# A change to a kernel

A Trainium2 kernel in Tile for eight cores. Each change is traced through the code before it is run; then its result is given, and at the end why.

## The inputs

From the reference program:

~~~python
D_MODEL = 1024
BATCH = 1
SEQ = 1024
DEPTH = 1
D_MIX = 2 * D_MODEL
SSD_WIDTH = D_MIX // 2
SSD_HEAD_DIM = 64
SSD_HEADS = SSD_WIDTH // SSD_HEAD_DIM
SSD_GROUPS = 2
SSD_HPG = SSD_HEADS // SSD_GROUPS
SSD_STATE = 128
CONV_WIDTH = 4
RET_WIDTH = D_MIX - SSD_WIDTH
RET_HEADS = 8
RET_V_DIM = RET_WIDTH // RET_HEADS
RET_QK_DIM = RET_V_DIM // 2
CHUNK = 128
D_FF = -(-8 * D_MODEL // (3 * 256)) * 256
ROPE_BASE = 10000.0
EPS = 1e-6
DT_MIN = 0.001
DT_MAX = 0.1
BC_WIDTH = SSD_GROUPS * SSD_STATE
CONV_CH = SSD_WIDTH + 2 * BC_WIDTH
QK_WIDTH = RET_HEADS * RET_QK_DIM
PROJ_SIZES = [SSD_WIDTH, CONV_CH, SSD_HEADS, QK_WIDTH, QK_WIDTH, RET_WIDTH, RET_WIDTH]
PROJ_SPLITS = [int(s) for s in np.cumsum(PROJ_SIZES)[:-1]]
D_PROJ = sum(PROJ_SIZES)
kernel_name = "hybrid_ssd_retention_parallel_heads"
_first_inputs = setup_float32
_narrow_inputs = setup_float32
~~~

The reference program's inputs, by name, type and shape, before any split over the cores:

~~~text
x: bfloat16 [1, 1024, 1024]
norm1_w: bfloat16 [1, 1024]
w_in: bfloat16 [1, 1024, 5648]
conv_w: bfloat16 [1, 4, 1536]
conv_b: bfloat16 [1, 1536]
dt_bias: bfloat16 [1, 16]
a_log: bfloat16 [1, 16]
d_skip: bfloat16 [1, 16]
ssd_norm_w: bfloat16 [1, 1024]
ret_norm_w: bfloat16 [1, 1024]
w_out: bfloat16 [1, 2048, 1024]
norm2_w: bfloat16 [1, 1024]
w_gate: bfloat16 [1, 1024, 2816]
w_up: bfloat16 [1, 1024, 2816]
w_down: bfloat16 [1, 2816, 1024]
final_norm_w: bfloat16 [1024]
~~~

## The kernel

This version passes the check below.

~~~python
import math
import numpy as np
import ml_dtypes
import concourse.bass as bass
import concourse.tile as tile
from concourse import mybir
from concourse.kernels.custom_comms.mesh import (
    tile_mesh_allgather_device,
    tile_mesh_alltoall_device,
)
from concourse.libnrt import (
    PhysicalAddress,
    get_dma_mask_from_physical,
    logical_to_physical_core_id,
)
from contextlib import ExitStack
BF = mybir.dt.bfloat16
F32 = mybir.dt.float32
ACT = mybir.ActivationFunctionType
ALU = mybir.AluOpType
GROUPS = [list(range(8))]
D = 1024
S = 1024
FF = 2816
EPS = 1e-6
NPRE = 5
def input_shard_spec():
    return {}
def _bf(a):
    return np.ascontiguousarray(np.asarray(a, dtype=np.float32).astype(ml_dtypes.bfloat16))
def _constants():
    f = np.float32
    c = {}
    c["ident"] = _bf(np.eye(128))
    perm = np.zeros((128, 128), f)
    for b in (0, 64):
        for m in range(32):
            perm[b + m + 32, b + m] = -1.0
            perm[b + m, b + m + 32] = 1.0
    c["perm"] = _bf(perm)
    half = 32
    inv = (10000.0 ** (-np.arange(half, dtype=np.float64) / half))
    ang = np.arange(S, dtype=np.float64)[None, :] * inv[:, None]
    cos = np.tile(np.cos(ang), (4, 1))
    sin = np.tile(np.sin(ang), (4, 1))
    cos[64:] *= 0.125
    sin[64:] *= 0.125
    c["cos"] = _bf(cos)
    c["sin"] = _bf(sin)
    lg = np.log1p(-np.exp2(-5.0 - np.arange(8, dtype=np.float64)))
    pos = np.arange(128, dtype=np.float64)
    diff = pos[None, :] - pos[:, None]
    mask = np.where(diff[None] >= 0, np.exp(np.maximum(diff, 0)[None] * lg[:, None, None]), 0.0)
    qd = np.exp((pos + 1)[None, :] * lg[:, None])
    qdb = np.broadcast_to(qd[:, None, :], (8, 128, 128))
    c["rethead"] = _bf(np.concatenate([mask, qdb], axis=2).reshape(1024, 256))
    kd = np.exp((127 - pos)[None, :] * lg[:, None])
    cd = np.broadcast_to(np.exp(128 * lg)[:, None], (8, 128))
    c["retsc"] = np.ascontiguousarray(np.stack([kd, cd], axis=2).astype(f).reshape(1024, 2))
    c["tri"] = np.where(diff >= 0, 1.0, 0.0).astype(f)
    sel = np.zeros((96, 32), f)
    for r in range(96):
        if r % 32 < 16:
            sel[r, r % 32] = 1.0
            sel[r, 16 + r % 32] = -1.0
    c["sel"] = _bf(sel)
    return c
def kernel(tc, ins, outs):
    nc = tc.nc
    pid = nc.partition_id()
    cst = {k: nc.inline_tensor(v, name="c_" + k) for k, v in _constants().items()}
    x_d = ins["x"][0]
    win = ins["w_in"][0].rearrange("(k p) n -> p k n", p=128)
    blk = pid // 2
    half = pid % 2
    grp = pid // 4
    es = ExitStack()
    with es:
        es.enter_context(nc.allow_non_contiguous_dma(reason="params"))
        wp = es.enter_context(tc.tile_pool(name="wp", bufs=1))
        fp = es.enter_context(tc.tile_pool(name="ffw", bufs=NPRE))
        ps = es.enter_context(tc.tile_pool(name="ps", bufs=6, space=bass.MemoryType.PSUM))
        pt = es.enter_context(tc.tile_pool(name="pt", bufs=2, space=bass.MemoryType.PSUM))
        sb = es.enter_context(tc.tile_pool(name="sb", bufs=1))
        rot = es.enter_context(tc.tile_pool(name="rot", bufs=2))
        es.enter_context(tc.manual_schedule())
        def T(shape, dt, name, tag=None):
            return sb.tile(shape, dt, name=name, tag=tag or name)
        def pst(name="p"):
            return ps.tile([128, 512], F32, name=name, tag="p")
        def ptt(name="t"):
            return pt.tile([128, 1024], BF, name=name, tag="t")
        def warm(n):
            p = pt.tile([128, 512], F32, name="warm", tag="t")
            for i in range(n):
                nc.tensor.matmul(p[:], ones[:], ones[:].unsqueeze(1).broadcast_to([128, 4, 128]), start=True, stop=True)
        def load_w(eng, w, off, n, o=0):
            eng.dma_start(w[:, :, o : o + n], win[:, :, bass.ds(off, n)])
        def table(eng, name, shape, dt, src):
            t = T(shape, dt, name)
            eng.dma_start(t[:], src)
            return t
        def col(name):
            return ins[name].rearrange("a c -> c a")
        def lane(name):
            return ins[name][0].rearrange("(k p) -> p k", p=128)
        hTh = [T([128, 9, 2, 128], BF, f"hT{i}") for i in range(4)]
        cc1 = ExitStack()
        cc = cc1.enter_context(tc.collective(replica_groups=GROUPS, shared_outs=[t[:] for t in hTh], sems=4))
        mhalf = T([128, 1], F32, "mhalf")
        nc.gpsimd.memset(mhalf[:], -0.5)
        wbc = T([128, 8, 128], BF, "wbc")
        wx = T([128, 8, 128], BF, "wx")
        wv = T([128, 8, 130], BF, "wv")
        wqk = T([128, 8, 128], BF, "wqk")
        wz = T([128, 8, 128], BF, "wz")
        wg_ = T([128, 8, 128], BF, "wgr")
        xo = table(nc.sync, "xo", [128, D], BF, x_d[bass.ds(pid * 128, 128), :])
        n1 = table(nc.sync, "n1", [128, 8], BF, lane("norm1_w"))
        ident = table(nc.sync, "ident", [128, 128], BF, cst["ident"][:, :])
        load_w(nc.sync, wbc, blk * 128 + 2048, 128)
        load_w(nc.sync, wv, pid * 128 + 3600, 128)
        cw = T([128, 2, 4], BF, "cw")
        cb = T([128, 2], BF, "cb")
        cwd = ins["conv_w"][0].rearrange("k c -> c k")
        for i, off, eng in ((1, blk * 128 + 1024, nc.gpsimd), (0, pid * 128, nc.sync)):
            eng.dma_start(cw[:, i, :], cwd[bass.ds(off, 128), :])
            eng.dma_start(cb[:, i : i + 1], col("conv_b")[bass.ds(off, 128), :])
        def gate(t):
            nc.vector.memset(t, 0.0)
        nc.scalar.preload_act_table_set("silu_and_others")
        epst = T([128, 1], F32, "epst")
        nc.vector.memset(epst[:], EPS)
        ones = T([128, 128], BF, "ones")
        nc.vector.memset(ones[:], 1.0)
        onesf = T([128, 128], F32, "onesf")
        nc.vector.memset(onesf[:], 1.0)
        for i in range(4):
            nc.vector.memset(hTh[i][:, 0, :, 125:128], 0.0)
        def rms_pow(ss):
            ms = rot.tile([128, 1], F32, name="ms")
            nc.vector.tensor_scalar(ms[:], ss[:, 0:1], ss[:, 1:2], EPS, op0=ALU.add, op1=ALU.add)
            r = rot.tile([128, 1], F32, name="r")
            nc.gpsimd.tensor_tensor(r[:], ms[:], mhalf[:], op=ALU.pow)
            return r
        def sq_act(src, ss):
            junk = rot.tile([128, 512], BF, name="junk")
            nc.scalar.activation(junk[:, 0 : src.shape[-1]], src, ACT.Square, scale=1.0 / 32, accum_out=ss)
        def sq_dve(src, ss):
            junk = rot.tile([128, 512], BF, name="junk2", tag="ta")
            nc.vector.scalar_tensor_tensor(junk[:], src, 1.0 / D, src, op0=ALU.mult, op1=ALU.mult, accum_out=ss)
        warm(11)
        ss = rot.tile([128, 2], F32, name="ss")
        sq_act(xo[:, 0:512], ss[:, 0:1])
        sq_dve(xo[:, 512:1024], ss[:, 1:2])
        r = rms_pow(ss)
        xn = T([128, D], BF, "xn", "L")
        nc.vector.tensor_scalar(xn[:, 0:512], xo[:, 0:512], r[:], None, op0=ALU.mult)
        nc.vector.tensor_scalar(xn[:, 512:1024], xo[:, 512:1024], r[:], None, op0=ALU.mult)
        hown = [T([128, 4, 128], BF, f"hown{i}") for i in range(2)]
        waits = []
        for i in range(4):
            p = ptt()
            for k in range(2):
                ch = i * 2 + k
                nc.tensor.transpose(p[:, k * 128 : (k + 1) * 128], xn[:, ch * 128 : (ch + 1) * 128], ident[:])
            if i == 1:
                gate(wv[0:1, 0, 128:129])
                load_w(nc.sync, wv, pid * 2 + 2560, 2, 128)
            k0 = (i % 2) * 2
            own = hown[i // 2][:, k0 : k0 + 2, :]
            nc.vector.tensor_tensor(
                own,
                p[:, 0:256].rearrange("p (k t) -> p k t", k=2),
                n1[:, i * 2 : i * 2 + 2].unsqueeze(2).broadcast_to([128, 2, 128]),
                op=ALU.mult,
            )
            dst = hTh[i][:, 1:9]
            inc = cc.remote_dma_broadcast_einops(
                dst.rearrange("p r k t -> p r (k t)"),
                own.rearrange("p k t -> p (k t)"),
                remote_sem=cc.sems[i],
                repeat="R p f -> S p R f",
            )
            waits.append((cc.sems[i], inc, hTh[i][:]))
        for sem, inc, dst in waits:
            cc.wait_inc(sem, inc, acquire=[dst])
        cc1.close()
        warm(10)
        cwf = T([128, 2, 4], F32, "cwf")
        nc.vector.tensor_copy(cwf[:], cw[:])
        cbf = T([128, 2], F32, "cbf")
        nc.vector.tensor_copy(cbf[:], cb[:])
        dg = T([128, 2, 4, 128], BF, "dg")
        for i in (1, 0):
            for k in range(4):
                nc.vector.tensor_scalar(dg[:, i, k, :], ident[:], cwf[:, i, k : k + 1], None, op0=ALU.mult)
        vm = T([128, 8], F32, "vm")
        nc.vector.tensor_reduce(vm[:], wv[:, :, 0:128], axis=mybir.AxisListType.X, op=ALU.add)
        nc.vector.tensor_scalar(vm[:], vm[:], 1.0 / 128, None, op0=ALU.mult)
        for k in range(8):
            nc.vector.tensor_scalar(wv[:, k, 0:128], wv[:, k, 0:128], vm[:, k : k + 1], None, op0=ALU.subtract)
        gate(wqk[0:1, 0, 0:1])
        load_w(nc.sync, wqk, pid * 64 + 2576, 64)
        load_w(nc.sync, wqk, pid * 64 + 3088, 64, 64)
        dtb = table(nc.sync, "dtb", [128, 2], BF, ins["dt_bias"][0:1, bass.ds(pid * 2, 2)].broadcast_to([128, 2]))
        alog = table(nc.sync, "alog", [128, 2], BF, ins["a_log"][0:1, bass.ds(pid * 2, 2)].broadcast_to([128, 2]))
        dsk = T([128, 1], BF, "dsk")
        for h in range(2):
            nc.sync.dma_start(
                dsk[h * 64 : (h + 1) * 64, :], col("d_skip")[bass.ds(pid * 2 + h, 1), :].broadcast_to([64, 1])
            )
        perm = table(nc.sync, "perm", [128, 128], BF, cst["perm"][:, :])
        cosT = table(nc.sync, "cosT", [128, S], BF, cst["cos"][:, :])
        sinT = table(nc.sync, "sinT", [128, S], BF, cst["sin"][:, :])
        tri = table(nc.sync, "tri", [128, 128], F32, cst["tri"][:, :])
        sel = table(nc.sync, "sel", [96, 32], BF, cst["sel"][:, :])
        rh = table(nc.sync, "rh", [128, 256], BF, cst["rethead"][bass.ds(pid * 128, 128), :])
        rs = table(nc.sync, "rs", [128, 2], F32, cst["retsc"][bass.ds(pid * 128, 128), :])
        load_w(nc.sync, wx, pid * 128 + 1024, 128)
        def htok(k, lo, n):
            return hTh[k // 2][:, 1 + lo : 1 + lo + n, k % 2, :]
        def proj(w, hf):
            p = pst()
            for k in range(8):
                nc.tensor.matmul(p[:], w[:, k, :], htok(k, hf * 4, 4), start=(k == 0), stop=(k == 7))
            return p
        ubc = T([128, 3 + 512], BF, "ubc")
        v = T([128, 8, 128], BF, "v")
        dtr = T([128, 8, 2], F32, "dtr")
        pm = pst()
        ph = pst()
        pvs = [pst() for c in range(4)]
        for kk in (range(0, 2), range(2, 4), range(4, 6), range(6, 8)):
            for k in kk:
                nc.tensor.matmul(
                    pm[:], wbc[:, k, :], hTh[k // 2][:, bass.ds(half * 4 + 1, 4), k % 2, :], start=(k == 0), stop=(k == 7)
                )
            for k in kk:
                nc.tensor.matmul(
                    ph[:, 0:3], wbc[:, k, :], hTh[k // 2][:, bass.ds(half * 4, 1), k % 2, 125:128], start=(k == 0), stop=(k == 7)
                )
            for c in range(4):
                for k in kk:
                    nc.tensor.matmul(pvs[c][:, 0:130], htok(k, c, 1), wv[:, k, :], start=(k == 0), stop=(k == 7))
        nc.vector.tensor_copy(ubc[:, 3:], pm[:])
        nc.vector.tensor_copy(ubc[:, 0:3], ph[:, 0:3])
        for c in range(4):
            nc.scalar.copy(v[:, c, :], pvs[c][:, 0:128])
            nc.vector.tensor_copy(dtr[:, c, :], pvs[c][:, 128:130])
        def vproj(c):
            p = pst()
            for j in range(2):
                for k in range(8):
                    nc.tensor.matmul(
                        p[:, j * 130 : (j + 1) * 130], htok(k, c + j, 1), wv[:, k, :], start=(k == 0), stop=(k == 7)
                    )
            pv = p[:, 0:260].rearrange("p (j n) -> p j n", j=2)
            nc.scalar.copy(v[:, c : c + 2, :], pv[:, :, 0:128])
            nc.vector.tensor_copy(dtr[:, c : c + 2, :], pv[:, :, 128:130])
        bco = T([128, 512], BF, "bco")
        p = pst()
        for k in range(4):
            nc.tensor.matmul(p[:], dg[:, 1, k, :], ubc[:, k : k + 512], start=(k == 0), stop=(k == 3))
        nc.scalar.activation(bco[:], p[:], ACT.Silu, bias=cbf[:, 1:2])
        ebc = T([128, 8, 512], BF, "ebc")
        tile_mesh_allgather_device(tc, ebc[:], bco[:], "R p f -> S p R f", replica_groups=GROUPS)
        vproj(4)
        vproj(6)
        gate(wz[0:1, 0, 0:1])
        load_w(nc.sync, wz, pid * 128, 128)
        load_w(nc.sync, wg_, pid * 128 + 4624, 128)
        rnw = table(nc.sync, "rnw", [128, 1], BF, col("ret_norm_w")[bass.ds(pid * 128, 128), :])
        snw = table(nc.sync, "snw", [128, 8], BF, lane("ssd_norm_w"))
        n2 = table(nc.sync, "n2", [128, 8], BF, lane("norm2_w"))
        fnw = table(nc.sync, "fnw", [128, D], BF, ins["final_norm_w"][:].unsqueeze(0).broadcast_to([128, D]))
        wo = wp.tile([128, 16, D], BF, name="wo")
        wod = ins["w_out"][0].rearrange("(k p) n -> p k n", p=128)
        wgd = ins["w_gate"][0].rearrange("(k p) n -> p k n", p=128)
        wud = ins["w_up"][0].rearrange("(k p) n -> p k n", p=128)
        wdd = ins["w_down"][0].rearrange("(k p) n -> p k n", p=128)
        fw = {}
        def ffn_loads(g, tags=None):
            if tags:
                fg = T([128, 8, 256], BF, f"fg{g}", tags[0])[:]
                fu = T([128, 8, 256], BF, f"fu{g}", tags[1])[:]
                fd = T([128, 2, D], BF, f"fd{g}", tags[2])[:]
            else:
                fg = fp.tile([128, 8, 256], BF, name="fg")[:]
                fu = fp.tile([128, 8, 256], BF, name="fu")[:]
                fd = fp.tile([128, 2, D], BF, name="fd")[:]
            fw[g] = (fg, fu, fd)
            return [
                (fg, wgd[:, :, g * 256 : (g + 1) * 256]),
                (fu, wud[:, :, g * 256 : (g + 1) * 256]),
                (fd, wdd[:, 2 * g : 2 * g + 2, :]),
            ]
        pending = [(wo[:, k : k + 4, :], wod[:, k : k + 4, :]) for k in (0, 4, 8, 12)]
        for g in range(NPRE):
            pending += ffn_loads(g)
        def release(n):
            todo = pending[:n]
            del pending[:n]
            if todo:
                gate(todo[0][0][0:1, 0, 0:1])
            for dst, src in todo:
                nc.sync.dma_start(dst, src)
        nc.vector.tensor_tensor(dtr[:], dtr[:], dtb[:].unsqueeze(1).broadcast_to([128, 8, 2]), op=ALU.add)
        nc.scalar.preload_act_table_set("natural_log_exp_and_others")
        aneg = T([128, 2], F32, "aneg")
        nc.scalar.activation(aneg[:], alog[:], ACT.Exp)
        ab = T([128, 8, 2], F32, "ab")
        nc.scalar.activation(ab[:], dtr[:], ACT.Abs)
        nc.scalar.activation(ab[:], ab[:], ACT.Exp, scale=-1.0)
        nc.scalar.activation(ab[:], ab[:], ACT.Ln, bias=1.0)
        qk = T([128, S], BF, "qk")
        ux = T([128, 3 + S], BF, "ux")
        cX = T([128, S], BF, "cX")
        qT = T([64, S], BF, "qT")
        kT = T([64, S], BF, "kT")
        qd = T([64, S], BF, "qd")
        nc.vector.memset(ux[:, 0:3], 0.0)
        tst = T([96, 128], BF, "tst")
        nc.vector.memset(tst[:], 0.0)
        dskf = T([128, 1], F32, "dskf")
        nc.vector.tensor_copy(dskf[:], dsk[:])
        dgd = T([128, 128], BF, "dgd")
        nc.vector.tensor_scalar(dgd[:], ident[:], dskf[:], None, op0=ALU.mult)
        rnwf = T([128, 1], F32, "rnwf")
        nc.vector.tensor_copy(rnwf[:], rnw[:])
        p = proj(wqk, 0)
        nc.scalar.copy(qk[:, 0:512], p[:])
        dt = T([128, 8, 2], F32, "dt")
        nc.vector.scalar_tensor_tensor(dt[:], dtr[:], 0.0, ab[:], op0=ALU.max, op1=ALU.add)
        dta = T([128, 16], F32, "dta")
        nc.vector.scalar_tensor_tensor(
            dta[:].rearrange("p (c h) -> p c h", h=2),
            dt[:],
            -1.0,
            aneg[:].unsqueeze(1).broadcast_to([128, 8, 2]),
            op0=ALU.mult,
            op1=ALU.mult,
        )
        p1 = pst()
        for k in range(4):
            nc.tensor.matmul(p1[:], wqk[:, k, :], htok(k, 4, 4), start=(k == 0), stop=False)
        pd = pst()
        nc.tensor.matmul(pd[0:16, 128:256], dta[:], tri[:], start=True, stop=True)
        nc.tensor.matmul(pd[:, 0:16], tri[:], dta[:], start=True, stop=True)
        nc.tensor.matmul(pd[:, 16:32], onesf[:], dta[:], start=True, stop=True)
        for k in range(4, 8):
            nc.tensor.matmul(p1[:], wqk[:, k, :], htok(k, 4, 4), start=False, stop=(k == 7))
        nc.scalar.copy(qk[:, 512:1024], p1[:])
        prot = [pst()]
        nc.tensor.matmul(prot[0][:], perm[:], qk[:, 0:512], start=True, stop=True)
        def rotary(hf):
            sl = slice(hf * 512, (hf + 1) * 512)
            ta = rot.tile([128, 512], BF, name="ta")
            tb = rot.tile([128, 512], BF, name="tb")
            nc.vector.tensor_tensor(tb[:], qk[:, sl], cosT[:, sl], op=ALU.mult)
            yield
            nc.vector.tensor_tensor(ta[:], prot[hf][:], sinT[:, sl], op=ALU.mult)
            yield
            nc.vector.tensor_tensor(qT[:, sl], ta[0:64, :], tb[0:64, :], op=ALU.add)
            yield
            nc.vector.tensor_tensor(kT[:, sl], ta[64:128, :], tb[64:128, :], op=ALU.add)
            nc.gpsimd.tensor_tensor(
                qd[:, sl].rearrange("p (c l) -> p c l", c=4),
                qT[:, sl].rearrange("p (c l) -> p c l", c=4),
                rh[0:64, 128:256].unsqueeze(1).broadcast_to([64, 4, 128]),
                op=ALU.mult,
            )
            yield
        r0 = rotary(0)
        acT = T([16, 128], F32, "acT")
        nc.vector.tensor_copy(acT[:], pd[0:16, 128:256])
        acs = T([128, 32], F32, "acs")
        nc.vector.tensor_copy(acs[:], pd[:, 0:32])
        for i in range(3):
            tb16 = T([16, 128], BF, f"tb16{i}")
            nc.vector.tensor_copy(tb16[:], acT[:])
            next(r0)
            nc.vector.tensor_copy(tst[32 * i : 32 * i + 16, :], tb16[:])
            if i < 2:
                acT2 = T([16, 128], F32, f"acT{i}")
                nc.vector.tensor_tensor(acT2[:], acT[:], tb16[:], op=ALU.subtract)
                acT = acT2
        next(r0)
        release(1)
        dece = T([128, 16], F32, "dece")
        nc.vector.tensor_tensor(dece[:], acs[:, 16:32], acs[:, 0:16], op=ALU.subtract)
        nc.scalar.activation(dece[:], dece[:], ACT.Exp)
        cdec = T([128, 16], F32, "cdec")
        nc.scalar.activation(cdec[:], acs[:, 16:32], ACT.Exp)
        p = proj(wx, 0)
        nc.scalar.copy(ux[:, 3:515], p[:])
        prot.append(pst())
        nc.tensor.matmul(prot[1][:], perm[:], qk[:, 512:1024], start=True, stop=True)
        for _ in rotary(1):
            pass
        release(2)
        p = proj(wx, 1)
        nc.scalar.copy(ux[:, 515:1027], p[:])
        cB = T([128, S], BF, "cB")
        cC = T([128, S], BF, "cC")
        nc.gpsimd.tensor_copy(cB[:].rearrange("p (r f) -> p r f", r=2), ebc[:, bass.ds(grp * 2, 2), :])
        nc.gpsimd.tensor_copy(cC[:].rearrange("p (r f) -> p r f", r=2), ebc[:, bass.ds(grp * 2 + 4, 2), :])
        L = T([128, 16, 128], BF, "L")
        E = T([128, 16, 128], BF, "E")
        def decay(g):
            p = pst()
            for j in range(4):
                ch = g * 4 + j
                nc.tensor.matmul(
                    p[:, j * 128 : (j + 1) * 128],
                    sel[:, ch : ch + 1].broadcast_to([96, 128]),
                    tst[:],
                    start=True,
                    stop=True,
                )
            pv = p[:].rearrange("p (c l) -> p c l", c=4)
            nc.scalar.activation(E[:, g * 4 : g * 4 + 4, :], pv, ACT.Exp)
            lp = rot.tile([128, 4, 128], F32, name="lp", tag="rstd")
            for j in range(4):
                ch = g * 4 + j
                nc.vector.tensor_scalar(
                    lp[:, j, :], pv[:, j, :], acs[:, ch : ch + 1], 0.0, op0=ALU.subtract, op1=ALU.min
                )
            nc.scalar.activation(L[:, g * 4 : g * 4 + 4, :], lp[:], ACT.Exp)
        decay(0)
        decay(1)
        scT = T([128, 8, 128], BF, "scT")
        for hf in range(2):
            p = pst()
            for j in range(4):
                cs = slice((hf * 4 + j) * 128, (hf * 4 + j + 1) * 128)
                nc.tensor.matmul(p[:, j * 128 : (j + 1) * 128], kT[:, cs], qT[:, cs], start=True, stop=True)
            nc.vector.tensor_tensor(
                scT[:, hf * 4 : hf * 4 + 4, :],
                p[:].rearrange("p (c l) -> p c l", c=4),
                rh[:, 0:128].unsqueeze(1).broadcast_to([128, 4, 128]),
                op=ALU.mult,
            )
        release(2)
        snwf = T([128, 8], F32, "snwf")
        nc.vector.tensor_copy(snwf[:], snw[:])
        def wo_scale(k):
            nc.gpsimd.tensor_scalar(wo[:, k, :], wo[:, k, :], snwf[:, k : k + 1], None, op0=ALU.mult)
        kt = T([128, 8, 64], BF, "ktok")
        p = ptt()
        for c in range(8):
            nc.tensor.transpose(p[:, c * 64 : (c + 1) * 64], kT[:, c * 128 : (c + 1) * 128], ident[0:64, 0:64])
        nc.scalar.mul(kt[:].rearrange("p c d -> p (c d)"), p[:, 0:512], rs[:, 0:1])
        decay(2)
        decay(3)
        Bt = T([128, 8, 128], BF, "Bt", "wv")
        p = ptt()
        for c in range(8):
            nc.tensor.transpose(p[:, c * 128 : (c + 1) * 128], cB[:, c * 128 : (c + 1) * 128], ident[:])
        nc.scalar.copy(Bt[:].rearrange("p c n -> p (c n)"), p[:])
        cbs = []
        for hf in range(2):
            p = pst()
            for j in range(4):
                cs = slice((hf * 4 + j) * 128, (hf * 4 + j + 1) * 128)
                nc.tensor.matmul(p[:, j * 128 : (j + 1) * 128], cB[:, cs], cC[:, cs], start=True, stop=True)
            cb1 = rot.tile([128, 512], BF, name="cbs", tag="tb")
            nc.vector.tensor_tensor(
                cb1[:].rearrange("p (c l) -> p c l", c=4),
                p[:].rearrange("p (c l) -> p c l", c=4),
                tri[:].unsqueeze(1).broadcast_to([128, 4, 128]),
                op=ALU.mult,
            )
            cbs.append(cb1)
        release(2)
        nc.scalar.preload_act_table_set("silu_and_others")
        for hf in range(2):
            p = pst()
            for k in range(4):
                nc.tensor.matmul(
                    p[:], dg[:, 0, k, :], ux[:, hf * 512 + k : hf * 512 + k + 512], start=(k == 0), stop=(k == 3)
                )
            nc.scalar.activation(cX[:, hf * 512 : (hf + 1) * 512], p[:], ACT.Silu, bias=cbf[:, 0:1])
        rst = T([64, 8, 128], F32, "rst")
        rsb = T([64, 8, 128], BF, "rsb")
        for hf in range(2):
            p = pst()
            for j in range(4):
                c = hf * 4 + j
                if c < 7:
                    nc.tensor.matmul(p[0:64, j * 128 : (j + 1) * 128], kt[:, c, :], v[:, c, :], start=True, stop=True)
            for j in range(4):
                c = hf * 4 + j
                if c == 0:
                    nc.vector.tensor_copy(rst[:, 1, :], p[0:64, 0:128])
                elif c < 7:
                    nc.vector.scalar_tensor_tensor(
                        rst[:, c + 1, :], rst[:, c, :], rs[0:64, 1:2], p[0:64, j * 128 : (j + 1) * 128], op0=ALU.mult, op1=ALU.add
                    )
        for k in range(4):
            wo_scale(k)
        nc.gpsimd.tensor_copy(rsb[:, 1:8, :], rst[:, 1:8, :])
        zs = T([128, S], BF, "zs")
        gs = T([128, S], BF, "gs")
        p = proj(wg_, 0)
        nc.scalar.activation(gs[:, 0:512], p[:], ACT.Silu)
        xd = T([128, 16, 64], BF, "xd", "wbc")
        xe = T([128, 16, 64], BF, "xe", "wx")
        p = ptt()
        for c in range(8):
            nc.tensor.transpose(p[:, c * 128 : (c + 1) * 128], cX[:, c * 128 : (c + 1) * 128], ident[:])
        nc.vector.tensor_tensor(
            xd[:],
            p[:].rearrange("p (c q) -> p c q", c=16),
            dt[:].rearrange("p c h -> p (c h)").unsqueeze(2).broadcast_to([128, 16, 64]),
            op=ALU.mult,
        )
        release(1)
        nc.gpsimd.tensor_tensor(xe[:], xd[:], dece[:].unsqueeze(2).broadcast_to([128, 16, 64]), op=ALU.mult)
        for k in range(4, 8):
            wo_scale(k)
        p = proj(wg_, 1)
        nc.scalar.activation(gs[:, 512:1024], p[:], ACT.Silu)
        Cs = E[:].rearrange("p (c h) l -> p c h l", h=2)
        sc = L[:].rearrange("p (c h) l -> p c h l", h=2)
        for hf in range(2):
            nc.vector.tensor_tensor(
                sc[:, hf * 4 : hf * 4 + 4],
                sc[:, hf * 4 : hf * 4 + 4],
                cbs[hf][:].rearrange("p (c l) -> p c l", c=4).unsqueeze(2).broadcast_to([128, 4, 2, 128]),
                op=ALU.mult,
            )
        release(2)
        nc.vector.tensor_tensor(
            Cs,
            Cs,
            cC[:].rearrange("p (c l) -> p c l", c=8).unsqueeze(2).broadcast_to([128, 8, 2, 128]),
            op=ALU.mult,
        )
        p = proj(wz, 0)
        nc.scalar.activation(zs[:, 0:512], p[:], ACT.Silu)
        sst = T([128, 8, 2, 64], F32, "sst")
        ssb = T([128, 8, 128], BF, "ssb", "wqk")
        for hf in range(2):
            p = pst()
            for j in range(4):
                c = hf * 4 + j
                if c < 7:
                    nc.tensor.matmul(
                        p[:, j * 128 : (j + 1) * 128],
                        Bt[:, c, :],
                        xe[:, 2 * c : 2 * c + 2, :].rearrange("p h q -> p (h q)"),
                        start=True,
                        stop=True,
                    )
            for j in range(4):
                c = hf * 4 + j
                if c == 0:
                    nc.vector.tensor_copy(sst[:, 1, :, :].rearrange("p h q -> p (h q)"), p[:, 0:128])
                elif c < 7:
                    for h in range(2):
                        nc.vector.scalar_tensor_tensor(
                            sst[:, c + 1, h, :],
                            sst[:, c, h, :],
                            cdec[:, 2 * c + h : 2 * c + h + 1],
                            p[:, j * 128 + h * 64 : j * 128 + h * 64 + 64],
                            op0=ALU.mult,
                            op1=ALU.add,
                        )
        nc.gpsimd.tensor_copy(ssb[:, 1:8, :], sst[:, 1:8].rearrange("p c h q -> p c (h q)"))
        release(2)
        p = proj(wz, 1)
        nc.scalar.activation(zs[:, 512:1024], p[:], ACT.Silu)
        nc.scalar.preload_act_table_set("natural_log_exp_and_others")
        rrecv = T([128, 8, 128], BF, "rrecv", "wgr")
        srecv = T([128, 8, 128], BF, "srecv", "ux")
        coll = ExitStack()
        cca = coll.enter_context(tc.collective(replica_groups=GROUPS, shared_outs=[rrecv[:], srecv[:]], sems=2))
        rbuf = T([128, S], BF, "rbuf", "cosT")
        py = []
        sqs = []
        for hf in range(2):
            p = pst()
            for j in range(4):
                c = hf * 4 + j
                o = p[:, j * 128 : (j + 1) * 128]
                nc.tensor.matmul(o, v[:, c, :], scT[:, c, :], start=True, stop=(c == 0))
                if c:
                    nc.tensor.matmul(o, rsb[:, c, :], qd[:, c * 128 : (c + 1) * 128], start=False, stop=True)
            sq = rot.tile([128, 512], BF, name="sq", tag="junk")
            nc.scalar.activation(sq[:], p[:], ACT.Square)
            py.append(p)
            sqs.append(sq)
        yns = []
        for hf in range(2):
            yn = rot.tile([128, 512], BF, name="yn", tag="ta")
            nc.vector.scalar_tensor_tensor(
                yn[:], py[hf][:], rnwf[:], gs[:, hf * 512 : (hf + 1) * 512], op0=ALU.mult, op1=ALU.mult
            )
            yns.append(yn)
        sbuf = T([128, S], BF, "sbufy", "wz")
        def ssd_out(hf):
            sl = slice(hf * 512, (hf + 1) * 512)
            p = pst()
            nc.tensor.matmul(p[:], dgd[:], cX[:, sl], start=True, stop=False)
            for j in range(4):
                c = hf * 4 + j
                for h in range(2):
                    o = p[64 * h : 64 * h + 64, j * 128 : (j + 1) * 128]
                    if c:
                        nc.tensor.matmul(o, ssb[:, c, h * 64 : h * 64 + 64], Cs[:, c, h, :], start=False, stop=False)
                    nc.tensor.matmul(o, xd[:, 2 * c + h, :], sc[:, c, h, :], start=False, stop=(j == 3))
            nc.vector.tensor_tensor(sbuf[:, sl], p[:], zs[:, sl], op=ALU.mult)
        p2s = []
        ssd_out(0)
        for hf in range(2):
            p2 = pst()
            nc.tensor.matmul(p2[:], ones[:], sqs[hf][:], start=True, stop=True)
            p2s.append(p2)
        ssd_out(1)
        warm(7)
        for hf in range(2):
            rstd = rot.tile([128, 512], F32, name="rstd")
            nc.scalar.activation(rstd[:], p2s[hf][:], ACT.Ln, bias=epst[:], scale=1.0 / 128)
            nc.scalar.activation(rstd[:], rstd[:], ACT.Exp, scale=-0.5)
            nc.vector.tensor_tensor(rbuf[:, hf * 512 : (hf + 1) * 512], yns[hf][:], rstd[:], op=ALU.mult)
        incs2 = cca.remote_dma_broadcast_einops(
            srecv[:], sbuf[:].rearrange("p (s f) -> p s f", s=8), remote_sem=cca.sems[1], rearrange="R P S F -> S P R F"
        )
        cca.wait_inc(cca.sems[1], incs2, acquire=[srecv[:]])
        incr = cca.remote_dma_broadcast_einops(
            rrecv[:], rbuf[:].rearrange("p (s f) -> p s f", s=8), remote_sem=cca.sems[0], rearrange="R P S F -> S P R F"
        )
        cca.wait_inc(cca.sems[0], incr, acquire=[rrecv[:]])
        coll.close()
        pending += ffn_loads(NPRE, ("hT0", "hT1", "sst"))
        pending += ffn_loads(NPRE + 1, ("hT2", "hT3", "E"))
        release(len(pending))
        sy2 = T([128, 8, 128], BF, "sy2", "sinT")
        nc.vector.tensor_tensor(sy2[:], srecv[:], srecv[:], op=ALU.mult)
        po = [[None, None], [None, None]]
        def sproj(g, o):
            p = pst()
            for k in range(4):
                nc.tensor.matmul(
                    p[:], srecv[:, g * 4 + k, :], wo[:, g * 4 + k, o * 512 : (o + 1) * 512], start=(k == 0), stop=(k == 3)
                )
            po[g][o] = p
        sproj(0, 0)
        pss = pt.tile([128, 512], F32, name="pss", tag="t")
        for k in range(8):
            g = k // 4
            nc.tensor.matmul(pss[:, g : g + 1], sy2[:, k, :], ones[:, 0:1], start=(k % 4 == 0), stop=(k % 4 == 3))
        sproj(1, 0)
        sproj(0, 1)
        sproj(1, 1)
        msg = T([128, 2], F32, "msg")
        nc.vector.tensor_scalar(msg[:], pss[:, 0:2], 1.0 / 512, EPS, op0=ALU.mult, op1=ALU.add)
        rg = T([128, 2], F32, "rg")
        nc.gpsimd.tensor_tensor(rg[:], msg[:], mhalf[:].broadcast_to([128, 2]), op=ALU.pow)
        x1 = T([128, D], F32, "x1", "rst")
        pr = []
        for o in range(2):
            sl = slice(o * 512, (o + 1) * 512)
            p = pst()
            for k in range(8):
                nc.tensor.matmul(p[:], rrecv[:, k, :], wo[:, 8 + k, sl], start=(k == 0), stop=(k == 7))
            pr.append(p)
        for o in range(2):
            sl = slice(o * 512, (o + 1) * 512)
            nc.vector.scalar_tensor_tensor(x1[:, sl], po[0][o][:], rg[:, 0:1], xo[:, sl], op0=ALU.mult, op1=ALU.add)
            nc.vector.scalar_tensor_tensor(x1[:, sl], po[1][o][:], rg[:, 1:2], x1[:, sl], op0=ALU.mult, op1=ALU.add)
        h2 = [T([128, 4, 128], BF, f"h2{i}", f"hown{i}") for i in range(2)]
        xb = T([128, D], BF, "xb", "L")
        ss = rot.tile([128, 2], F32, name="ss")
        for i in range(2):
            sl = slice(i * 512, (i + 1) * 512)
            nc.vector.tensor_tensor(xb[:, sl], pr[i][:], x1[:, sl], op=ALU.add)
            if i == 0:
                nc.vector.tensor_tensor(x1[:, sl], pr[i][:], x1[:, sl], op=ALU.add)
                sq_act(x1[:, sl], ss[:, 0:1])
        for i in range(2):
            if i == 1:
                warm(2)
            p = ptt()
            for k in range(4):
                nc.tensor.transpose(p[:, k * 128 : (k + 1) * 128], xb[:, (i * 4 + k) * 128 : (i * 4 + k + 1) * 128], ident[:])
            nc.vector.tensor_tensor(
                h2[i][:],
                p[:, 0:512].rearrange("p (k t) -> p k t", k=4),
                n2[:, i * 4 : i * 4 + 4].unsqueeze(2).broadcast_to([128, 4, 128]),
                op=ALU.mult,
            )
        nc.vector.tensor_tensor(x1[:, 512:1024], pr[1][:], x1[:, 512:1024], op=ALU.add)
        sq_act(x1[:, 512:1024], ss[:, 1:2])
        nc.scalar.preload_act_table_set("silu_and_others")
        rn = rms_pow(ss)
        drn = T([128, 128], F32, "drn")
        nc.vector.tensor_scalar(drn[:], ident[:], rn[:], None, op0=ALU.mult)
        rbc = T([128, 128], F32, "rbc")
        da = pst()
        db = pst()
        def down(g, au, halves=(0, 1)):
            fd = fw[g][2]
            for acc, o in [((da, 0), (db, 512))[i] for i in halves]:
                for j in range(2):
                    nc.tensor.matmul(
                        acc[:],
                        au[:, j * 128 : (j + 1) * 128],
                        fd[:, j, o : o + 512],
                        start=(g == 0 and j == 0),
                        stop=(g == 10 and j == 1),
                    )
        aus = {}
        for g in range(11):
            if g >= NPRE + 2:
                for dst, src in ffn_loads(g):
                    nc.sync.dma_start(dst, src)
            fg, fu, fd = fw[g]
            p = pst()
            for w, o in ((fg, 0), (fu, 256)):
                for j in range(2):
                    for k in range(8):
                        nc.tensor.matmul(
                            p[:, o + j * 128 : o + (j + 1) * 128],
                            w[:, k, j * 128 : (j + 1) * 128],
                            h2[k // 4][:, k % 4, :],
                            start=(k == 0),
                            stop=(k == 7),
                        )
            if g == 1:
                pr = pt.tile([128, 512], F32, name="prn", tag="t")
                nc.tensor.matmul(pr[:, 0:128], onesf[:], drn[:], start=True, stop=True)
                nc.scalar.copy(rbc[:], pr[:, 0:128])
            if g >= 2:
                down(g - 2, aus[g - 2])
            for gg, pp in ([] if g == 0 else [(0, p0), (1, p)] if g == 1 else [(g, p)]):
                gu = rot.tile([128, 512], BF, name="gu", tag="tb")
                nc.vector.tensor_tensor(
                    gu[:].rearrange("p (j t) -> p j t", j=4),
                    pp[:].rearrange("p (j t) -> p j t", j=4),
                    rbc[:].unsqueeze(1).broadcast_to([128, 4, 128]),
                    op=ALU.mult,
                )
                ga = rot.tile([128, 256], BF, name="ga")
                nc.scalar.activation(ga[:], gu[:, 0:256], ACT.Silu)
                au = T([128, 256], BF, "au", f"au{gg % 3}")
                nc.vector.tensor_tensor(au[:], ga[:], gu[:, 256:512], op=ALU.mult)
                aus[gg] = au
            p0 = p
        parts = [(1, 4, 0, "hT0"), (4, 8, 0, "hT1"), (1, 4, 1, "hT2"), (4, 8, 1, "hT3")]
        every = [T([128, b - a, 512], BF, f"every{a}{o}", tag) for a, b, o, tag in parts]
        for t in every:
            nc.gpsimd.memset(t[:], 0.0)
        cc9 = ExitStack()
        cc = cc9.enter_context(tc.collective(replica_groups=GROUPS, shared_outs=[t[:] for t in every], sems=4))
        down(9, aus[9], (0,))
        down(10, aus[10], (0,))
        down(9, aus[9], (1,))
        down(10, aus[10], (1,))
        ss = rot.tile([128, 4], F32, name="ss4")
        xf = T([128, D], F32, "xf", "ebc")
        nc.vector.tensor_tensor(x1[:, 0:512], da[:], x1[:, 0:512], op=ALU.add)
        sq_act(x1[:, 0:512], ss[:, 0:1])
        nc.vector.tensor_tensor(xf[:, 0:512], x1[:, 0:512], fnw[:, 0:512], op=ALU.mult)
        nc.vector.tensor_scalar(ss[:, 3:4], ss[:, 0:1], EPS, None, op0=ALU.add)
        for i in range(2):
            sl = slice(512 + i * 256, 768 + i * 256)
            nc.vector.tensor_tensor(x1[:, sl], db[:, i * 256 : (i + 1) * 256], x1[:, sl], op=ALU.add)
            sq_act(x1[:, sl], ss[:, 1 + i : 2 + i])
        ms = rot.tile([128, 1], F32, name="ms")
        nc.vector.tensor_scalar(ms[:], ss[:, 1:2], ss[:, 2:3], ss[:, 3:4], op0=ALU.add, op1=ALU.add)
        r = rot.tile([128, 1], F32, name="r")
        nc.gpsimd.tensor_tensor(r[:], ms[:], mhalf[:], op=ALU.pow)
        nc.vector.tensor_tensor(xf[:, 512:1024], x1[:, 512:1024], fnw[:, 512:1024], op=ALU.mult)
        yo = T([128, D], BF, "yo", "cB")
        nc.vector.tensor_scalar(yo[:, 0:512], xf[:, 0:512], r[:], None, op0=ALU.mult)
        nc.scalar.mul(yo[:, 512:1024], xf[:, 512:1024], r[:])
        od = outs[0][0].rearrange("(r p) f -> p r f", p=128)
        if True:
            for arm in tc.SwitchCoreId([mybir.EngineType.Pool]):
                base = arm.logical - arm.logical % 8
                me = arm.logical % 8
                phys = [logical_to_physical_core_id(base + q, arm.node_id_4) for q in range(8)]
                masks = [get_dma_mask_from_physical(q, phys[0]) for q in phys]
                if me == 0:
                    cc.wait_entry_barrier(synchronizes=[t[:] for t in every])
                    for i, (a, b, o, _) in enumerate(parts):
                        total = sum(bin(m).count("1") for m in masks[a:b])
                        cc.wait_inc(cc.sems[i], total, acquire=[every[i][:]])
                else:
                    pa = PhysicalAddress.from_phys(phys[0], node_id=arm.node_id_4)
                    for i, (a, b, o, _) in enumerate(parts):
                        if not a <= me < b:
                            continue
                        cc.remote_dma(
                            every[i][:, me - a, :],
                            yo[:, o * 512 : (o + 1) * 512],
                            remote_sem=cc.sems[i],
                            pid=pa.pnc,
                            routing_id=pa.rid,
                            dma_engine_mask=masks[me],
                        )
        cc9.close()
        nc.scalar.dma_start(od[:, 0, :], yo[:])
        for t, (a, b, o, _) in zip(every, parts):
            nc.sync.dma_start(od[:, a:b, o * 512 : (o + 1) * 512], t[:])
~~~

## The check

Each version is built for the chip and then run in the instruction-level simulator with its race detector on. The run must end, and the outputs must be finite and agree with the reference within bounds. A version can fail by a data race, a semaphore race, a deadlock, NaN or inf, wrong values, a read of memory that it has not written, or a refusal by the build. The simulator fills memory that was never written with NaN and refuses most reads of bytes that still belong to an earlier tile. Tile gives a tile its slot at its first write; tiles of one tag take their slots in the order in which the code first writes them, while other ready work may be reordered; a deadlock over slots is found when the kernel is built. The race detector takes semaphore waits and drains, with what follows from them, as order. Queue order serves between TensorE's matmuls and transposes, except in the row-tile case below; on another engine it does not order a compute instruction's write after an earlier compute instruction's read, whatever the distance. It also counts as data races, when nothing orders them, two engines on one PSUM bank and 32-partition quadrant, reads included; two matmuls from different row tiles of one tiling mode into one bank and quadrant; and two Pool instructions in which different Q7 cores both read or both write the same 16 partitions, the cores being counted from each operand's start partition. A wait on an engine's compute instruction covers its earlier compute instructions. Most reads of SBUF or PSUM bytes last written under another tensor's name are refused, padding included.

## Change 1, to the kernel above

~~~diff
--- before.py
+++ after.py
@@ -271,7 +271,7 @@
         load_w(nc.sync, wz, pid * 128, 128)
         load_w(nc.sync, wg_, pid * 128 + 4624, 128)
         rnw = table(nc.sync, "rnw", [128, 1], BF, col("ret_norm_w")[bass.ds(pid * 128, 128), :])
-        snw = table(nc.sync, "snw", [128, 8], BF, lane("ssd_norm_w"))
+        snw = table(nc.sync, "snw", [128, 1], BF, col("ssd_norm_w")[bass.ds(pid * 128, 128), :])
         n2 = table(nc.sync, "n2", [128, 8], BF, lane("norm2_w"))
         fnw = table(nc.sync, "fnw", [128, D], BF, ins["final_norm_w"][:].unsqueeze(0).broadcast_to([128, D]))
         wo = wp.tile([128, 16, D], BF, name="wo")
@@ -314,6 +314,8 @@
         nc.scalar.activation(ab[:], ab[:], ACT.Exp, scale=-1.0)
         nc.scalar.activation(ab[:], ab[:], ACT.Ln, bias=1.0)
         qk = T([128, S], BF, "qk")
+        cB = T([128, S], BF, "cB")
+        cC = T([128, S], BF, "cC")
         ux = T([128, 3 + S], BF, "ux")
         cX = T([128, S], BF, "cX")
         qT = T([64, S], BF, "qT")
@@ -326,8 +328,8 @@
         nc.vector.tensor_copy(dskf[:], dsk[:])
         dgd = T([128, 128], BF, "dgd")
         nc.vector.tensor_scalar(dgd[:], ident[:], dskf[:], None, op0=ALU.mult)
-        rnwf = T([128, 1], F32, "rnwf")
-        nc.vector.tensor_copy(rnwf[:], rnw[:])
+        nc.gpsimd.tensor_copy(cB[:].rearrange("p (r f) -> p r f", r=2), ebc[:, bass.ds(grp * 2, 2), :])
+        nc.gpsimd.tensor_copy(cC[:].rearrange("p (r f) -> p r f", r=2), ebc[:, bass.ds(grp * 2 + 4, 2), :])
         p = proj(wqk, 0)
         nc.scalar.copy(qk[:, 0:512], p[:])
         dt = T([128, 8, 2], F32, "dt")
@@ -401,10 +403,6 @@
         release(2)
         p = proj(wx, 1)
         nc.scalar.copy(ux[:, 515:1027], p[:])
-        cB = T([128, S], BF, "cB")
-        cC = T([128, S], BF, "cC")
-        nc.gpsimd.tensor_copy(cB[:].rearrange("p (r f) -> p r f", r=2), ebc[:, bass.ds(grp * 2, 2), :])
-        nc.gpsimd.tensor_copy(cC[:].rearrange("p (r f) -> p r f", r=2), ebc[:, bass.ds(grp * 2 + 4, 2), :])
         L = T([128, 16, 128], BF, "L")
         E = T([128, 16, 128], BF, "E")
         def decay(g):
@@ -423,10 +421,13 @@
             lp = rot.tile([128, 4, 128], F32, name="lp", tag="rstd")
             for j in range(4):
                 ch = g * 4 + j
-                nc.vector.tensor_scalar(
-                    lp[:, j, :], pv[:, j, :], acs[:, ch : ch + 1], 0.0, op0=ALU.subtract, op1=ALU.min
-                )
-            nc.scalar.activation(L[:, g * 4 : g * 4 + 4, :], lp[:], ACT.Exp)
+                if g % 2 == 0:
+                    nc.vector.tensor_scalar(
+                        lp[:, j, :], pv[:, j, :], acs[:, ch : ch + 1], 0.0, op0=ALU.subtract, op1=ALU.min
+                    )
+                else:
+                    nc.scalar.activation(lp[:, j, :], pv[:, j, :], ACT.Relu, bias=acs[:, ch : ch + 1], scale=-1.0)
+            nc.scalar.activation(L[:, g * 4 : g * 4 + 4, :], lp[:], ACT.Exp, scale=1.0 if g % 2 == 0 else -1.0)
         decay(0)
         decay(1)
         scT = T([128, 8, 128], BF, "scT")
@@ -442,10 +443,6 @@
                 op=ALU.mult,
             )
         release(2)
-        snwf = T([128, 8], F32, "snwf")
-        nc.vector.tensor_copy(snwf[:], snw[:])
-        def wo_scale(k):
-            nc.gpsimd.tensor_scalar(wo[:, k, :], wo[:, k, :], snwf[:, k : k + 1], None, op0=ALU.mult)
         kt = T([128, 8, 64], BF, "ktok")
         p = ptt()
         for c in range(8):
@@ -497,8 +494,6 @@
                     nc.vector.scalar_tensor_tensor(
                         rst[:, c + 1, :], rst[:, c, :], rs[0:64, 1:2], p[0:64, j * 128 : (j + 1) * 128], op0=ALU.mult, op1=ALU.add
                     )
-        for k in range(4):
-            wo_scale(k)
         nc.gpsimd.tensor_copy(rsb[:, 1:8, :], rst[:, 1:8, :])
         zs = T([128, S], BF, "zs")
         gs = T([128, S], BF, "gs")
@@ -517,8 +512,6 @@
         )
         release(1)
         nc.gpsimd.tensor_tensor(xe[:], xd[:], dece[:].unsqueeze(2).broadcast_to([128, 16, 64]), op=ALU.mult)
-        for k in range(4, 8):
-            wo_scale(k)
         p = proj(wg_, 1)
         nc.scalar.activation(gs[:, 512:1024], p[:], ACT.Silu)
         Cs = E[:].rearrange("p (c h) l -> p c h l", h=2)
@@ -539,6 +532,10 @@
         )
         p = proj(wz, 0)
         nc.scalar.activation(zs[:, 0:512], p[:], ACT.Silu)
+        rnwf = T([128, 1], F32, "rnwf")
+        nc.vector.tensor_copy(rnwf[:], rnw[:])
+        snwf = T([128, 1], F32, "snwf")
+        nc.vector.tensor_copy(snwf[:], snw[:])
         sst = T([128, 8, 2, 64], F32, "sst")
         ssb = T([128, 8, 128], BF, "ssb", "wqk")
         for hf in range(2):
@@ -572,11 +569,11 @@
         p = proj(wz, 1)
         nc.scalar.activation(zs[:, 512:1024], p[:], ACT.Silu)
         nc.scalar.preload_act_table_set("natural_log_exp_and_others")
-        rrecv = T([128, 8, 128], BF, "rrecv", "wgr")
+        rrecv = T([128, 8, 130], BF, "rrecv", "wgr")
         srecv = T([128, 8, 128], BF, "srecv", "ux")
         coll = ExitStack()
         cca = coll.enter_context(tc.collective(replica_groups=GROUPS, shared_outs=[rrecv[:], srecv[:]], sems=2))
-        rbuf = T([128, S], BF, "rbuf", "cosT")
+        rbuf = T([128, 8, 130], BF, "rbuf", "cosT")
         py = []
         sqs = []
         for hf in range(2):
@@ -610,34 +607,49 @@
                     if c:
                         nc.tensor.matmul(o, ssb[:, c, h * 64 : h * 64 + 64], Cs[:, c, h, :], start=False, stop=False)
                     nc.tensor.matmul(o, xd[:, 2 * c + h, :], sc[:, c, h, :], start=False, stop=(j == 3))
-            nc.vector.tensor_tensor(sbuf[:, sl], p[:], zs[:, sl], op=ALU.mult)
+            return p
+        psq = ptt("psq")[:].bitcast(F32)
+        def ssd_evac(hf, p):
+            sl = slice(hf * 512, (hf + 1) * 512)
+            u = rot.tile([128, 512], BF, name="u", tag="tb")
+            nc.vector.tensor_tensor(u[:], p[:], zs[:, sl], op=ALU.mult)
+            nc.vector.tensor_scalar(sbuf[:, sl], u[:], snwf[:], None, op0=ALU.mult)
+            su = rot.tile([128, 512], BF, name="su", tag="junk")
+            nc.scalar.activation(su[:], u[:], ACT.Square, scale=1.0 / math.sqrt(512))
+            return su
         p2s = []
-        ssd_out(0)
+        pso = [ssd_out(0)]
         for hf in range(2):
             p2 = pst()
             nc.tensor.matmul(p2[:], ones[:], sqs[hf][:], start=True, stop=True)
             p2s.append(p2)
-        ssd_out(1)
-        warm(7)
+        sus = [ssd_evac(0, pso[0])]
+        pso.append(ssd_out(1))
+        sus.append(ssd_evac(1, pso[1]))
         for hf in range(2):
             rstd = rot.tile([128, 512], F32, name="rstd")
             nc.scalar.activation(rstd[:], p2s[hf][:], ACT.Ln, bias=epst[:], scale=1.0 / 128)
             nc.scalar.activation(rstd[:], rstd[:], ACT.Exp, scale=-0.5)
-            nc.vector.tensor_tensor(rbuf[:, hf * 512 : (hf + 1) * 512], yns[hf][:], rstd[:], op=ALU.mult)
+            nc.vector.tensor_tensor(rbuf[:, hf * 4 : hf * 4 + 4, 0:128], yns[hf][:].rearrange("p (s f) -> p s f", s=4), rstd[:].rearrange("p (s f) -> p s f", s=4), op=ALU.mult)
+        for c in range(8):
+            nc.tensor.matmul(
+                psq[:, c : c + 1], sus[c // 4][:, (c % 4) * 128 : (c % 4 + 1) * 128], ones[:, 0:1], start=True, stop=True
+            )
+        warm(7)
+        nc.vector.tensor_copy(rbuf[:, :, 128], psq[:, 0:8])
+        nc.vector.tensor_tensor(rbuf[:, :, 129], psq[:, 0:8], rbuf[:, :, 128], op=ALU.subtract)
         incs2 = cca.remote_dma_broadcast_einops(
             srecv[:], sbuf[:].rearrange("p (s f) -> p s f", s=8), remote_sem=cca.sems[1], rearrange="R P S F -> S P R F"
         )
         cca.wait_inc(cca.sems[1], incs2, acquire=[srecv[:]])
         incr = cca.remote_dma_broadcast_einops(
-            rrecv[:], rbuf[:].rearrange("p (s f) -> p s f", s=8), remote_sem=cca.sems[0], rearrange="R P S F -> S P R F"
+            rrecv[:], rbuf[:], remote_sem=cca.sems[0], rearrange="R P S F -> S P R F"
         )
         cca.wait_inc(cca.sems[0], incr, acquire=[rrecv[:]])
         coll.close()
         pending += ffn_loads(NPRE, ("hT0", "hT1", "sst"))
         pending += ffn_loads(NPRE + 1, ("hT2", "hT3", "E"))
         release(len(pending))
-        sy2 = T([128, 8, 128], BF, "sy2", "sinT")
-        nc.vector.tensor_tensor(sy2[:], srecv[:], srecv[:], op=ALU.mult)
         po = [[None, None], [None, None]]
         def sproj(g, o):
             p = pst()
@@ -647,15 +659,17 @@
                 )
             po[g][o] = p
         sproj(0, 0)
-        pss = pt.tile([128, 512], F32, name="pss", tag="t")
-        for k in range(8):
-            g = k // 4
-            nc.tensor.matmul(pss[:, g : g + 1], sy2[:, k, :], ones[:, 0:1], start=(k % 4 == 0), stop=(k % 4 == 3))
         sproj(1, 0)
         sproj(0, 1)
         sproj(1, 1)
         msg = T([128, 2], F32, "msg")
-        nc.vector.tensor_scalar(msg[:], pss[:, 0:2], 1.0 / 512, EPS, op0=ALU.mult, op1=ALU.add)
+        nc.vector.tensor_reduce(
+            msg[:],
+            rrecv[:, :, 128:130].rearrange("p (g r) o -> p g r o", g=2),
+            axis=mybir.AxisListType.XY,
+            op=ALU.add,
+        )
+        nc.vector.tensor_scalar(msg[:], msg[:], EPS, None, op0=ALU.add)
         rg = T([128, 2], F32, "rg")
         nc.gpsimd.tensor_tensor(rg[:], msg[:], mhalf[:].broadcast_to([128, 2]), op=ALU.pow)
         x1 = T([128, D], F32, "x1", "rst")
@@ -664,7 +678,7 @@
             sl = slice(o * 512, (o + 1) * 512)
             p = pst()
             for k in range(8):
-                nc.tensor.matmul(p[:], rrecv[:, k, :], wo[:, 8 + k, sl], start=(k == 0), stop=(k == 7))
+                nc.tensor.matmul(p[:], rrecv[:, k, 0:128], wo[:, 8 + k, sl], start=(k == 0), stop=(k == 7))
             pr.append(p)
         for o in range(2):
             sl = slice(o * 512, (o + 1) * 512)
~~~

### Trace

1. Hunks in order.
 - `snw` becomes [128,1], loaded from `ssd_norm_w` rows pid*128..+127.
 - `cB`, `cC` and their two Pool copies move ahead of `proj(wqk, 0)`; `rnwf` moves down beside a [128,1] `snwf`.
 - `decay(g)` for odd g writes `lp` on ScalarE with Relu.
 - `wo_scale` goes.
 - `rrecv` (tag wgr) and `rbuf` (tag cosT) become [128,8,130].
 - `ssd_out` returns its PSUM tile; `ssd_evac` adds `u` (tag tb) and `su` (tag junk); `psq` (pt pool, tag t) takes eight one-column matmuls.
 - Two VectorE writes fill `rbuf` columns 128 and 129.
 - `sy2` and `pss` go; `msg` is reduced from `rrecv`.

2. `snw`. `lane` reads `ins[name][0]` as 1024 values, so `col("ssd_norm_w")` is [1024,1] and the slice is [128,1]. Before, `wo[:, k, :]` row p was multiplied by weight k*128+p, and `srecv[:, k, :]` comes from rank k. Now rank k multiplies its own `sbuf` by weight k*128+p before sending. The product in `sproj` is the same up to one bf16 rounding.

3. Moved copies. Who writes `ebc`? `tile_mesh_allgather_device(tc, ebc[:], bco[:], ...)`, which stands earlier than the new site. The copies are the first writes of `cB` and `cC`; the only later tile of tag cB is `yo`. Could Pool block on the gather and hold up something the gather needs? The printed work feeding it (`bco`: matmuls, a ScalarE Silu) is earlier and not on Pool after this point. The next Pool work, `qd` in `rotary`, merely starts later. Both copies start at partition 0 on every operand, so core k stays on partitions 16k to 16k+15.

4. `rnwf` and `snwf` are written by VectorE after `proj(wz, 0)`; the first reads are `yn` and `ssd_evac`, both below. `rnw` and `snw` are loaded far above.

5. `decay`. For g=0 and 2 nothing changes. For g=1 and 3: lp = relu(acs − pv) = −min(pv − acs, 0), then Exp with scale −1.0 gives exp(min(pv − acs, 0)), the same as before. `lp[:, j, :]` for j=0..3 is fully written; bias is an fp32 [128,1]. Is Relu in the loaded set? `natural_log_exp_and_others` is active, and the Trainium skill (ScalarE: Activation LUTs) has relu as filler in every set. Both readers of that bank are then ScalarE, so no second engine meets them.

6. Removed `wo_scale`. It carried Pool waits on the `wo` loads and PE waits on Pool. Now `sproj` and the `pr` matmuls read `wo` straight after `nc.sync.dma_start(dst, src)`; these are tracked accesses of one tile. All four `wo` pieces leave in the early `release` calls (1+2+2), so none is left unloaded.

7. Space. Slots rise from 2048 to 2080 bytes for wgr and for cosT; `snw` and `snwf` stay in one 32-byte unit. Total in bytes: wo 32768; ffw 5×12288 = 61440; rot 2×(3×1024 + 2048 + 512 + 4×32) = 11520. The sb pool: hT 18432; five 2048 tiles (wbc, wx, wqk, wz, xo) 10240; wv and wgr 4160; L 4096; hown 2048; dg 2048; perm through rs with the new cosT 5504; ubc, v, dtr, bco 4192; ebc 8192; fnw 2048; qk, ux, cX 6176; qT, kT, qd 6144; cB, cC, E, scT 10240; rst, rsb, zs, gs, sst 14336; and the small ones (ident, ones, onesf, acT, tb16, ktok, drn, rbc, au and the like) about 8500, giving roughly 106370. The sum is near 212100 against about 208 KiB (about 212,800). The margin is about 700 bytes after a growth of 64, so it fits, with no new tag added.

8. Rot slots (two each). tag junk: `sq`0 and `sq`1 hold both; `su`0 is first written by `ssd_evac(0, ...)`, after the p2 matmuls that finish both `sq` tiles. `su`1 takes the other. The next junk is `sq_act` after the collective, when the `psq` matmuls are done. tag tb: the `cbs` pair was consumed by the `sc` products; `u`0 and `u`1 follow; `gu` is later. No tile waits on a later one.

9. PSUM slots. Pool ps has six: py0, py1, pso0, p2, p2, pso1 is six, and `yn` and Square free the py pair anyway. Afterwards four `sproj` plus two `pr` need six; p2s are freed by Ln, pso by `u`. Pool pt: `psq` is first written by matmul c=0, then `warm(7)` takes the other slot; `pss` is gone, and the next is the `h2` transposes. Is there a cycle? PE runs ssd_out(0), p2, p2, ssd_out(1), psq; `su`1 on ScalarE needs `u`1 on VectorE, which needs ssd_out(1), already issued on PE. That is acyclic.

10. `psq` contents. [128,1024] bf16 viewed as F32 is [128,512], one bank. c=0: `sus[0][:, 0:128]` against `ones[:, 0:1]` to column 0; c=4: `sus[1][:, 0:128]`; c=7: `sus[1][:, 384:512]`. Each has start=True. Does a later start wipe earlier columns? The Trainium skill (PSUM) says the first-matmul flag clears bits, not data, and each column takes one matmul. Reads touch only columns 0 to 7, so the rest of the bank is never read.

11. `rbuf`. hf=0 fills rows 0..3 of columns 0..127, hf=1 rows 4..7; column 128 is bf16(psq), column 129 the remainder. All 8×130 elements are written before the send. The subtract has one PSUM input and one SBUF input, which VectorE allows.

12. Exchange. "R P S F -> S P R F" with F=130 matches `rrecv` [128,8,130] on every core; runs are 260 bytes at even offsets. The helper's size rules are not printed. `rbuf[:, s]` holds sums for token chunk s, so `rrecv[:, k, 128:130]` on rank s is rank k's partial for its tokens.

13. `msg`. The view is [128,2,4,2], reduced XY into fp32 [128,2], group = ranks 0-3 and 4-7. Square with scale 1/√512 already gives /512, so adding EPS matches the old expression, and `u` is before the weight as `srecv` was. The read follows `cca.wait_inc(cca.sems[0], incr, acquire=[rrecv[:]])`. Matmuls now use `rrecv[:, k, 0:128]`.

14. Weighing. No fault was found in values, slots, order or operands. The riskiest new access is the reduce over the two extra `rrecv` columns; the two `rbuf` column writes and the acquire on `rrecv` close it. Residual doubt lies in the thin space margin and the unprinted 260-byte send rules. The forecast is that it should pass.

Verdict before the run: it passes the check (chance of passing: 82 in 100).

### Result

The version passed the check.

## Why change 1 passed

A near version produced NaN or inf:

~~~text
concourse.bass_interp.WorkerFailure: Worker process crashed during simulation: 1 (exit code 1), 8 (exit code 1)
Worker 1 raised bass_rust.NonfiniteError: rbuf_774 has 1 nan elements, 0.006009615384615385%
(The other workers' errors are in this exception's `raised`, and on stderr.)
~~~

From that version to this one:

~~~diff
--- before.py
+++ after.py
@@ -637,5 +637,6 @@
             )
         warm(7)
-        nc.vector.tensor_copy(rbuf[:, :, 128:130].bitcast(F32), psq[:, 0:8].unsqueeze(2))
+        nc.vector.tensor_copy(rbuf[:, :, 128], psq[:, 0:8])
+        nc.vector.tensor_tensor(rbuf[:, :, 129], psq[:, 0:8], rbuf[:, :, 128], op=ALU.subtract)
         incs2 = cca.remote_dma_broadcast_einops(
             srecv[:], sbuf[:].rearrange("p (s f) -> p s f", s=8), remote_sem=cca.sems[1], rearrange="R P S F -> S P R F"
@@ -665,6 +666,6 @@
         nc.vector.tensor_reduce(
             msg[:],
-            rrecv[:, :, 128:130].bitcast(F32).rearrange("p (g r) o -> p g (r o)", g=2),
-            axis=mybir.AxisListType.X,
+            rrecv[:, :, 128:130].rearrange("p (g r) o -> p g r o", g=2),
+            axis=mybir.AxisListType.XY,
             op=ALU.add,
         )
~~~

The fragile place is the pair of extra columns in `rbuf`, a bf16 tile that carries a value kept to more than bf16 precision. The near version wrote `rbuf[:, :, 128:130].bitcast(F32)`, so each fp32 sum occupied two bf16 elements. The upper half of a finite fp32 is a finite bf16, but the lower half is arbitrary mantissa bits. When the eight bits in a bf16 exponent's place are all ones and the fraction is not zero, that element reads as NaN. The message fits: it reports one NaN in `rbuf`, 0.006009615 %. One of all 128×8×130 = 133120 elements would be an eighth of that; 1 of 16640 = 128×130 gives exactly it, so the check likely looked at one chunk's 130 columns. That the simulator tested the elements of `rbuf`, sent as bf16, at that dtype comes from the message.

The passing lines store numbers: column 128 is the bf16 rounding of `psq[:, 0:8]`, column 129 is the remainder. Both are finite for finite sums, and `tensor_reduce` over `axis=mybir.AxisListType.XY` adds them back into fp32 `msg`. The split keeps more than a single bf16 would.

The trace in hindsight. The forecast was right. Step 11 decided it with "column 128 is bf16(psq), column 129 the remainder", and step 13 with the XY reduce into fp32. Neither asked whether each stored bf16 element is a finite number, which is the danger the near version met. The space sum in step 7 recounts to about 212096 bytes, about 700 below the limit of about 212,800. Step 12 left the send helper's size rules open, and step 7 the margin; the pass settles both for the build and the simulator; no run on a chip is shown.

To carry over. When a bf16 tile that is read or sent as bf16 is made to carry a wider value, check that each element is a finite number at that dtype: a rounded value plus remainder is, the halves of a bitcast fp32 need not be.
